# A change to a kernel

A Trainium2 kernel in Tile. Each change is traced through the code before it is run; then its result is given, and at the end why.

## The inputs

From the reference program:

~~~python
D_MODEL = 1024
BATCH = 1
SEQ = 256
DEPTH = 2
RWKV_HEADS = 8
RWKV_HEAD_DIM = 64
RWKV_WIDTH = RWKV_HEADS * RWKV_HEAD_DIM
DECAY_LORA = 64
ICLR_LORA = 64
GATE_LORA = 128
RWKV_GN_EPS = 64e-5
RWKV_COLS = 3 * RWKV_WIDTH + DECAY_LORA + ICLR_LORA + GATE_LORA
RWKV_SPLITS = (RWKV_WIDTH, 2 * RWKV_WIDTH, 3 * RWKV_WIDTH, 3 * RWKV_WIDTH + DECAY_LORA, 3 * RWKV_WIDTH + DECAY_LORA + ICLR_LORA)
NSA_Q_HEADS = 8
NSA_KV_HEADS = 2
NSA_GROUP = NSA_Q_HEADS // NSA_KV_HEADS
NSA_HEAD_DIM = 64
NSA_WIDTH = NSA_Q_HEADS * NSA_HEAD_DIM
CMP_STRIDE = 16
CMP_BLOCK = 2 * CMP_STRIDE
CMP_HIDDEN = 256
SEL_BLOCK = 64
SEL_TOPK = 16
WINDOW = 512
Q_BLOCK = 128
FORCE_SCORE = 1e4
NEG_INF = -1e30
ROPE_THETA = 500000.0
ROPE_DIM = NSA_HEAD_DIM // 4
KV_COLS = 6 * NSA_KV_HEADS * NSA_HEAD_DIM
NSA_GATE_COLS = 3 * NSA_Q_HEADS
MERGE_COLS = 2 * D_MODEL
IN_COLS = RWKV_COLS + NSA_WIDTH + KV_COLS + NSA_GATE_COLS + MERGE_COLS
N_EXPERTS = 16
N_GROUPS = 4
TOP_K = 2
D_EXPERT = 512
~~~

The reference program's inputs, by name, type and shape:

~~~text
x: float32 [1, 256, 1024]
c: float32 [1, 1024]
w_ada: float32 [2, 1024, 6144]
b_ada: float32 [2, 6144]
norm_g: float32 [2, 2, 1024]
w_in: float32 [2, 1024, 5144]
b_in: float32 [2, 5144]
rwkv_mu: float32 [2, 1792]
rwkv_w0: float32 [2, 512]
rwkv_w2: float32 [2, 64, 512]
rwkv_a0: float32 [2, 512]
rwkv_a2: float32 [2, 64, 512]
rwkv_g2: float32 [2, 128, 512]
rwkv_k_k: float32 [2, 512]
rwkv_k_a: float32 [2, 512]
rwkv_r_k: float32 [2, 8, 64]
rwkv_gn_g: float32 [2, 512]
rwkv_gn_b: float32 [2, 512]
qk_norm_g: float32 [2, 4, 64]
cmp_pos: float32 [2, 2, 32, 64]
cmp_w1: float32 [2, 2, 2048, 256]
cmp_w2: float32 [2, 2, 256, 64]
w_up_rwkv: float32 [2, 512, 1024]
w_up_nsa: float32 [2, 512, 1024]
w_out: float32 [2, 1024, 1024]
router_w: float32 [1024, 16]
router_b: float32 [16]
exp_w_gate: float32 [2, 16, 1024, 512]
exp_w_up: float32 [2, 16, 1024, 512]
exp_w_down: float32 [2, 16, 512, 1024]
~~~

## The kernel

This version passes the check below. Parts that the changes do not touch are left out, as marked.

~~~python
import itertools
import math
from contextlib import ExitStack, contextmanager
import numpy as np
import concourse.bass as bass
import concourse.tile as tile
from concourse import mybir
from concourse._compat import with_exitstack
F32 = mybir.dt.float32
F32R = mybir.dt.float32r
I32 = mybir.dt.int32
AF = mybir.ActivationFunctionType
ALU = mybir.AluOpType
AX = mybir.AxisListType
T = 256
D = 1024
# ... lines 17 to 25 stand in the diff
K = dict(mlo=0, olo=0, at='a', pt='a', ss='v', ch=0, kp='v', bon='p', al='v', ysq='p', ya='p', yc='v', tha='p', ar='p', m='v', rsq='a', rope='p', ps=(2, 2, 2, 1, 1), mab=(0, 0, 0))
MS, MP, MQ = K["mab"]
XB = 4
SQV = 0
DUM = 0
RA_N, RB_N, RC_N, RE_N = 3, 5, 7, 2
NEG = -1e30
TINY = float(np.finfo(np.float32).tiny)
DEC = 0.5 * math.exp(-0.5)
GELU_C = math.sqrt(2.0 / math.pi)
MAGIC = float(0x5F3759DF)
# ... lines 37 to 44 stand in the diff
R_B, R_G = 0, 1304
NR = 1304 + 256
M_WA, M_G2, M_C2, M_CP, M_WG = 0, 512, 1024, 1280, 1312
NM = 1312 + 192
def _rope(pos):
    inv = np.power(np.float32(500000.0), -np.arange(8, dtype=np.float32) * np.float32(2.0) / np.float32(16))
    ang = pos.astype(np.float32)[:, None] * inv[None, :].astype(np.float32)
    return np.cos(ang).astype(np.float32), np.sin(ang).astype(np.float32)
def _constants():
    m_, c = np.zeros((128, NC), np.float32), np.zeros((128, NR_), np.float32)
    p = np.arange(128)
    m_[:, C_ID:C_ID + 128] = np.eye(128)
    c[:, C_B64:C_B64 + 128] = p[:, None] // 64 == p[None, :] // 64
    m_[:, C_TRI:C_TRI + 128] = p[:, None] < p[None, :]
    s, t = (p % 64)[:, None], np.arange(64)[None, :]
# ... lines 60 to 62 left out
    c[:, C_AM + 128:C_AM + 256] = np.where(p[None, :] <= p[:, None], 0.0, NEG)
    n = np.arange(16)
    for qt in range(2):
        for g in range(2):
            m = np.full((128, 2, 16), NEG, np.float32)
            ok = (n[None, :] * 16 + 31 <= (qt * 128 + p)[:, None]) & (n[None, :] < 15)
            m[:, g, :] = np.where(ok, 0.0, NEG)
# ... lines 70 to 72 left out
    for i, l in enumerate((8, 16, 32)):
        m = (s // (2 * l) == t // (2 * l)) & ((s // l) % 2 == 0) & ((t // l) % 2 == 1)
        c[:, C_LM + 64 * i:C_LM + 64 * i + 64] = m
    c[:, C_BM:C_BM + 8] = s // 8 == np.arange(8)[None, :]
    c[:, C_DJ:C_DJ + 8] = (p % 8)[:, None] == np.arange(8)[None, :]
# ... lines 78 to 83 stand in the diff
    co, si = _rope(np.arange(16) * 16 + 31)
    c[:32, C_CC:C_CC + 8] = np.tile(co, (2, 1))
    c[:32, C_CS:C_CS + 8] = np.tile(si, (2, 1))
    c[:, C_ST:C_ST + 32] = (p % 32)[:, None] == np.arange(32)[None, :]
    c[:, C_RI] = p >= 31
    c[:, C_RI + 1] = 1.0
    return np.concatenate([m_, c], axis=1)
@with_exitstack
def tile_trunk(ctx: ExitStack, tc: tile.TileContext, a: dict, layers=L, dump=None):
    nc = tc.nc
    ve, ac, po, pe, sp = nc.vector, nc.scalar, nc.gpsimd, nc.tensor, nc.sync
    dump = dump or (lambda *x: None)
    cst = ctx.enter_context(tc.tile_pool(name="cst", bufs=1))
    ringa = ctx.enter_context(tc.tile_pool(name="ringa", bufs=RA_N, reuse_waits="tile"))
    ringd = ctx.enter_context(tc.tile_pool(name="ringd", bufs=1, reuse_waits="tile"))
    lay = ctx.enter_context(tc.tile_pool(name="lay", bufs=1))
    tn = ctx.enter_context(tc.tile_pool(name="tn", bufs=2))
    phase = {}
    def psum_phase(name, **bufs):
# ... lines 103 to 105 left out
        phase["pool"] = phase["stack"].enter_context(
            tc.tile_pool(name="ps" + name, bufs=2, space=bass.MemoryType.PSUM, reuse_waits="tile"))
        phase["bufs"] = bufs
    def ps(tag):
        return phase["pool"].tile([128, 512], F32, name="ps_" + tag, tag=tag, bufs=phase["bufs"][tag])
    C = cst.tile([128, NC], F32, name="C")
    ac.dma_start(C[:, 0:128], a["cst"][:, 0:128])
    ident = C[:, C_ID:C_ID + 128]
    ones = cst.tile([128, 128], F32, name="ones")
    ve.memset(ones, 1.0)
# ... lines 116 to 118 left out
    rw = cst.tile([128, NK * NE + NE], F32, name="rw")
    @contextmanager
    def later(n):
        tc.cur_priority += n
        yield
        tc.cur_priority -= n
    def load(name, *idx, pool=None):
        w = (pool or ringa).tile([128, 2048], F32, name="w", tag="w")
        src = a[name]
        for i in idx:
            src = src[i]
        sp.dma_start(w, src)
        return w
    def rsqrt_n(x, n, pool, parts=128):
        it = pool.tile([128, n], I32, name="rs_i", tag=f"rs_i{n}", bufs=2)[:parts]
        h = pool.tile([128, n], F32, name="rs_h", tag=f"rs_h{n}", bufs=2)[:parts]
        t = pool.tile([128, n], F32, name="rs_t", tag=f"rs_t{n}", bufs=2)[:parts]
        ve.tensor_scalar(it, x.bitcast(I32), 1, None, op0=ALU.logical_shift_right)
# ... lines 137 to 172 left out
        ve.tensor_scalar(cs, cs, 0.5, 0.5, op0=ALU.mult, op1=ALU.add)
# ... lines 174 to 185 left out
        for tt in range(2):
# ... lines 187 to 201 left out
        for tt in range(2):
# ... lines 203 to 211 left out
    def split(hi, lo, x, e=ve):
        ac.activation(hi, x, AF.Copy)
        e.tensor_sub(lo, x, hi.bitcast(F32))
    def split_w(pool, w, e=ve):
        wh, wl = [pool.tile([128, NK, 128], F32R, name=f"w2{i}", tag=f"w2{i}") for i in range(2)]
# ... lines 217 to 223 left out
    persist = {}
# ... lines 225 to 234 left out
    with tc.tile_pool(name="start", bufs=8, reuse_waits="tile") as start:
        csx = start.tile([128, NK, 32], F32, name="csx", tag="csx", bufs=1)
        ve.tensor_copy(csx, bc(cs.unsqueeze(2), [128, NK, 32]))
        part = start.tile([128, 1], F32, name="part", tag="part", bufs=1)
        ve.memset(part, 1.0 / 32)
        for ci in range(4):
            p = ps("mm")
# ... lines 242 to 254 left out
    for l in range(layers):
# ... lines 256 to 261 left out
        hT = lay.tile([128, NK, T + 1], F32, name="hT", tag="hT")
# ... lines 263 to 266 left out
        R = lay.tile([128, NR_], F32, name="R", tag="R")
# ... lines 268 to 288 left out
        win = persist.pop("win", {})
        def wcol(ci, l=l, win=win):
# ... lines 291 to 295 left out
        RP = ExitStack()
        rk3 = RP.enter_context(tc.tile_pool(name=f"ri{l}", bufs=1, reuse_waits="tile", side="right"))
        rk2 = RP.enter_context(tc.tile_pool(name=f"rk{l}", bufs=1, reuse_waits="tile", side="right"))
        RQ = ExitStack()
        rk1 = RQ.enter_context(tc.tile_pool(name=f"rp{l}", bufs=1, reuse_waits="tile"))
        def rt(shape, name, bufs=1, dt=F32):
            return (rk3 if name in ("Xs", "TT", "Tm", "Al") else rk2).tile([128] + shape, dt, name=name, tag=name, bufs=bufs)
        def rp(shape, name, bufs=1, dt=F32):
            return rk1.tile([128] + shape, dt, name=name, tag=name, bufs=bufs)
        def proj(col, j, out):
            ci, o = col
            w = wcol(ci)
            p = ps("mm")
# ... lines 309 to 321 left out
        crow = lay.tile([128, D], F32, name="crow", tag="crow")
        sp.dma_start(crow, a["c"].to_broadcast([128, D]))
        for i in range(4):
            t = rt([4, 64], "Xs", 2).rearrange("p c n -> p (c n)")
            part = crow[:, 256 * i:256 * i + 256]
# ... lines 327 to 335 left out
        ac.activation(sgl, x13, AF.Tanh, scale=0.5)
        ve.tensor_scalar(sgl, sgl, 0.5, 0.5, op0=ALU.mult, op1=ALU.add)
# ... lines 338 to 348 left out
        def channels(p):
            cols = [((2 + 3 * p + i) // 2, 128 * ((2 + 3 * p + i) % 2)) for i in range(3)]
# ... lines 351 to 355 left out
        def prep(p):
# ... lines 357 to 412 left out
            rkp = rp([T], "iG")
# ... lines 414 to 446 left out
        def inverse(p, AR, AT, RB, SC, UV, bkt, GP, gT, bon):
            heads = [slice(64 * h, 64 * h + 64) for h in range(2)]
            def products(p, x, y):
                for c in range(4):
                    for s in heads:
                        pe.matmul(p[s, c * 64:c * 64 + 64], lhsT=x[s, c, :], rhs=y(s, c), start=True, stop=True,
                                  skip_group_check=True)
                return p[:, 0:256].rearrange("p (c n) -> p c n", c=4)
            def turned(x):
                p = products(ps("rw"), x, lambda s, c: ident[s, s])
# ... lines 457 to 467 left out
            pab = ps("rw")
# ... lines 469 to 471 left out
            X = rt([4, 8], "X", 2)
# ... lines 473 to 477 left out
            TT = rt([4, 64], "TT", 2)
# ... lines 479 to 481 left out
            for li in range(3):
                Al = rt([4, 64], "Al", 2)
                ENG[K["al"]].tensor_mul(Al, AT, R[:, C_LM + 64 * li:C_LM + 64 * li + 64].unsqueeze(1).to_broadcast([128, 4, 64]))
                px = products(ps("rw"), Al, lambda s, c: Tm[s, c, :])
                Xs = rt([4, 64], "Xs", 2)
                ac.activation(Xs, px, AF.Copy)
                p2 = products(ps("rw"), Xs, lambda s, c: TT[s, c, :])
                TTn = rt([4, 64], "TT", 2) if li < 2 else TTd
                ve.tensor_sub(TTn, TT, p2)
                TT = TTn
# ... lines 492 to 494 left out
        def chain(p, TTd, AR, AT, RB, SC, UV, bkt, GP, gT, bon):
# ... lines 496 to 498 left out
            for c in range(4):
                for h in range(2):
                    s = slice(64 * h, 64 * h + 64)
                    pe.matmul(pR[s, c * 64:c * 64 + 64], lhsT=SC[:, c, s], rhs=UV[:, c, s], start=(c == 0), stop=(c == 0),
                              skip_group_check=True)
                if c:
                    pe.matmul(pR[:, c * 64:c * 64 + 64], lhsT=AR[:, c, 0:128], rhs=S, start=False, stop=True,
                              skip_group_check=True)
# ... lines 507 to 523 left out
                if c < 3:
                    for h in range(2):
                        s = slice(64 * h, 64 * h + 64)
                        pe.matmul(pS[s, 0:64], lhsT=bkt[:, c, s], rhs=UV[:, c, s], start=True, stop=True,
                                  skip_group_check=True)
# ... lines 529 to 538 left out
                if c:
                    pe.matmul(pY[:, c * 64:c * 64 + 64], lhsT=AR[:, c, 128:256], rhs=S, start=False, stop=True,
                              skip_group_check=True)
# ... lines 542 to 582 left out
        def nt(shape, name, bufs=1, dt=F32, pool=None):
# ... lines 584 to 620 left out
            p = ps("mm")
# ... lines 622 to 624 left out
            p = ps("mm")
# ... lines 626 to 650 left out
            p = ps("mm")
# ... lines 652 to 664 left out
            ph = ps("mm")
# ... lines 666 to 762 left out
        def nt(shape, name, bufs=1, dt=F32):
# ... lines 764 to 802 left out
        for g in range(2):
            E = []
            for qt in range(2):
# ... lines 806 to 811 left out
                    p = ps("rw" if r % 2 else "tr")
# ... lines 813 to 828 left out
                for r in range(4):
                    for b in range(2):
                        if K["ss"] == "a" or (K["ss"] == "x" and b):
                            ac.activation(S_[:, r, b, 0:n], S_[:, r, b, 0:n], AF.Copy, scale=sm_[:, r, b:b + 1])
# ... lines 833 to 836 left out
            for hp in range(2):
# ... lines 838 to 840 left out
                for i in range(2):
                    r = 2 * hp + i
                    PT = PTs[:, 768 * i:768 * i + 768].rearrange("p (b n) -> p b n", b=2)
                    for b in range(2):
                        p = ps("rw" if b else "tr")
                        pe.transpose(p[:, 0:128], E[0][:, r, b, 0:128], ident)
                        pe.transpose(p[:, 128:256], E[1][:, r, b, 0:128], ident)
                        pe.transpose(p[:, 256:384], E[1][:, r, b, 128:256], ident)
# ... lines 849 to 851 left out
                for b in range(2):
                    for i in range(2):
                        pe.matmul(po_[64 * i:64 * i + 64, 0:256], lhsT=VS[:, 0, b, 64 * g:64 * g + 64],
                                  rhs=pts[i][:, b, 0:256], start=(b == 0), stop=False, skip_group_check=True)
                    for i in range(2):
                        pe.matmul(po_[64 * i:64 * i + 64, 128:256], lhsT=VS[:, 1, b, 64 * g:64 * g + 64],
                                  rhs=pts[i][:, b, 256:384], start=False, stop=False, skip_group_check=True)
                for i in range(2):
                    pe.matmul(po_[64 * i:64 * i + 64, 0:256], lhsT=VC[:, 2 * hp + i, :], rhs=PcT[:, g, :],
                              start=False, stop=True, skip_group_check=True)
                ac.activation(ybT[:, 2 * g + hp, :], po_[:, 0:256], AF.Copy)
        dump(f"yb{l}", ybT)
        merges(16, h2)
        while todo:
# ... lines 866 to 869 left out
        E_ = ExitStack()
        ringb = E_.enter_context(tc.tile_pool(name=f"ringb{l}", bufs=RB_N, reuse_waits="tile", side="right"))
        bg = E_.enter_context(tc.tile_pool(name=f"bg{l}", bufs=1, reuse_waits="tile", side="right"))
        U = ExitStack()
        wsp = U.enter_context(tc.tile_pool(name=f"wsu{l}", bufs=2, reuse_waits="tile", side="right"))
        mm_ = U.enter_context(tc.tile_pool(name=f"mm{l}", bufs=1, reuse_waits="tile", side="right"))
        mx_ = P.enter_context(tc.tile_pool(name=f"mx{l}", bufs=1, reuse_waits="tile"))
        y2, m2 = [[p_.tile([128, NK, T], F32R, name=f"{n}2{i}") for i in range(2)] for n, p_ in (("y", mx_), ("m", mm_))]
        ms_ = lay.tile([128, 1024], F32, name="ms_", tag="hT")
        gmh = tn.tile([128, NK], F32, name="gmh", tag="gmh")
# ... lines 880 to 893 stand in the diff
        for j in range(NK):
            p = ps("mm")
            w2 = [wsp.tile([128, NK, 128], F32R, name=f"w2{i}", tag=f"w2{i}") for i in range(2)]
            for i in range(2):
                ks = slice(4 * i, 4 * i + 4)
# ... lines 899 to 901 left out
            ve.scalar_tensor_tensor(m1, mth[:, 2 * j, :], 1.0, p[:, 0:256], op0=ALU.add, op1=ALU.mult)
            ve.scalar_tensor_tensor(m, mth[:, 2 * j + 1, :], 1.0, p[:, 256:512], op0=ALU.add, op1=ALU.mult)
            ENG[K["m"]].tensor_add(m, m, m1)
            split(m2[0][:, j, :], m2[1][:, j, :], m)
# ... lines 906 to 912 stand in the diff
        hs = hb[:, 0:512]
        rwg = hs[:, 0:128].rearrange("p (k e) -> p k e", e=NE)
        ve.tensor_mul(rwg, rw[:, 0:NK * NE].rearrange("p (k e) -> p k e", e=NE), bc(G2.unsqueeze(2), [128, NK, NE]))
        ht = bg.tile([128, 2, D], F32, name="ht", tag="ht")
        pL = ps("rc")
        for d in range(NK):
            pe.matmul(pL[0:16, 64:65], lhsT=rw[:, 16 * d:16 * d + 16], rhs=mod[:, 24 + d:25 + d], start=(d == 0),
                      stop=(d == NK - 1), skip_group_check=True)
        lg = tn.tile([128, 128], F32, name="lg", tag="nt1")
        ve.tensor_copy(lg[0:16], pL[0:16, 64:65].to_broadcast([16, 128]))
        pl = ps("tr")
        pe.transpose(pl[:, 0:16], lg[0:16], ident[0:16, 0:16])
        lb = lay.tile([128, 16], F32, name="lb", tag="lb")
        ac.activation(lb, pl[:, 0:16], AF.Copy)
        ss = tn.tile([128, 2, 4], F32, name="ss", tag="ss")
        for d in range(NK):
            w = wo[d // 2]
            p = ps("mm")
            mm3(p[:, 0:T], split_w(wsp, w[:, :, (d % 2) * 128:(d % 2) * 128 + 128], po if K["olo"] and d % K["olo"] == 2 else ve), m2)
            ve.scalar_tensor_tensor(xT[:, d, :], p[:, 0:T], gmh[:, d:d + 1], xT[:, d, :], op0=ALU.mult, op1=ALU.add)
            if d % 2:
                p = ps("tr")
                for i in range(2):
                    for tt in range(2):
                        pe.transpose(p[:, tt * 256 + i * 128:tt * 256 + i * 128 + 128],
                                     xT[:, d - 1 + i, tt * 128:tt * 128 + 128], ident)
                junk = [tn.tile([128, T], F32, name="nt1", tag="nt1") for _ in range(2)]
# ... lines 940 to 946 left out
                ac.activation(ht[:, :, d * 128 - 128:d * 128 + 128], p.rearrange("p (a n) -> p a n", a=2), AF.Copy)
            for tt in range(2):
                pe.matmul(pL[:, 16 * tt:16 * tt + 16], lhsT=xT[:, d, tt * 128:tt * 128 + 128], rhs=rwg[:, d, :],
                          start=(d == 0 and tt == 0), stop=(d == NK - 1), skip_group_check=True)
# ... lines 951 to 953 left out
        def mt(shape, name, bufs=1, dt=F32):
            return mo.tile([128] + shape, dt, name=name, tag=name, bufs=bufs)
        gfh = mt([NK], "gfh")
        ve.tensor_scalar(gfh, mod[:, 40:48], 0.5, None, op0=ALU.mult)
        ms = tn.tile([128, 2], F32, name="ms", tag="ms")
        ve.tensor_reduce(ms, ss, axis=AX.X, op=ALU.add)
        ve.tensor_scalar(ms, ms, 1.0 / D, 1e-6, op0=ALU.mult, op1=ALU.add)
        rs = rsqrt(ms, 2, tn)
        rs2 = rsqrt(ms, 2, tn)
        sco = mt([2, 16], "sco")
# ... lines 964 to 969 stand in the diff
        g8 = ssc.rearrange("p a (g i) -> p (a g) i", i=4)
        pr6 = hs[:, 160:208].rearrange("p (a b) -> p a b", b=6)
        ve.tensor_add(pr6[:, :, 0:3], g8[:, :, 0:3], g8[:, :, 1:4])
        ve.tensor_add(pr6[:, :, 3:5], g8[:, :, 0:2], g8[:, :, 2:4])
        ve.tensor_add(pr6[:, :, 5:6], g8[:, :, 0:1], g8[:, :, 3:4])
        gs = hs[:, 208:216].rearrange("p (a b) -> p a b", b=4)
        ve.tensor_reduce(gs.rearrange("p a g -> p (a g)"), pr6, axis=AX.X, op=ALU.max)
        hsTs = [hb[:, o:o + 4 * n].rearrange("p (f s) -> p f s", f=4) for o, n in ((512, 128), (1024, 64))]
        scr = hb[:, 512:1024]
        def ranks(x, m, name):
            xi, xj = x.unsqueeze(3).to_broadcast([128, m, 4, 4]), x.unsqueeze(2).to_broadcast([128, m, 4, 4])
            o = 32 * (m - 2)
            gt, eq = [scr[:, o + i * 16 * m:o + (i + 1) * 16 * m].rearrange("p (m i j) -> p m i j", m=m, i=4) for i in range(2)]
            ve.tensor_tensor(gt, xj, xi, op=ALU.is_gt)
            ve.tensor_tensor(eq, xj, xi, op=ALU.is_equal)
            low = C[:, C_LOW:C_LOW + 16].rearrange("p (i j) -> p i j", i=4).unsqueeze(1).to_broadcast([128, m, 4, 4])
            ve.tensor_mul(eq, eq, low)
            ve.tensor_add(gt, gt, eq)
            r = hs[:, 384 + 8 * (m - 2):384 + 8 * (m - 2) + 4 * m].rearrange("p (m i) -> p m i", i=4)
            ve.tensor_reduce(r, gt, axis=AX.X, op=ALU.add)
            return r
        gr = ranks(gs, 2, "g")
        ve.tensor_scalar(gr, gr, 0.0, None, op0=ALU.is_equal)
        er = ranks(g8, 8, "e")
        sel = mt([2, 16], "sel")
        s8 = sel.rearrange("p a (g i) -> p (a g) i", i=4)
        ve.tensor_scalar(s8, er, 1.5, None, op0=ALU.is_lt)
        ve.tensor_mul(s8, s8, gr.rearrange("p a g -> p (a g)").unsqueeze(2).to_broadcast([128, 8, 4]))
        wt = mt([2, 16], "wt")
        ve.tensor_mul(wt, sco, sel)
        wsum = mt([2], "wsum")
# ... lines 1001 to 1078 stand in the diff
                ac.activation(h[:, o], p_g[:, o], AF.Tanh, scale=0.5)
                ve.scalar_tensor_tensor(h[:, o], h[:, o], 1.0, p_g[:, o], op0=ALU.add, op1=ALU.mult)
                ve.scalar_tensor_tensor(h[:, o], p_u[:, o], sw, h[:, o], op0=ALU.mult, op1=ALU.mult)
        def turn(h, parts, hsT):
            for i in range(2):
                p = ps("tr")
                for f in range(2):
                    pe.transpose(p[:, f * parts:f * parts + parts], h[:, 256 * i + f * 128:256 * i + f * 128 + 128],
                                 ident[0:parts, 0:parts])
                ac.activation(hsT[:, 2 * i:2 * i + 2].rearrange("p f s -> p (f s)"), p[:, 0:2 * parts], AF.Copy)
        def scatter(p, cols, pss=None, store=False):
            split(ys[:, 0], ys[:, 1], p)
            for j in range(0, len(cols), 2):
                p = ps("rw")
                for i, (d, o, ohT) in enumerate(cols[j:j + 2]):
                    for n in range(2):
                        pe.matmul(p[:, i * 256:i * 256 + 256], lhsT=ys[:, n, o:o + 128], rhs=ohT, start=(n == 0), stop=(n == 1),
                                  skip_group_check=True)
                for i, (d, o, ohT) in enumerate(cols[j:j + 2]):
                    ve.scalar_tensor_tensor(xT[:, d, :], p[:, i * 256:i * 256 + 256], gfh[:, d:d + 1], xT[:, d, :],
                                            op0=ALU.mult, op1=ALU.add)
                    if store:
# ... lines 1101 to 1192 stand in the diff
                scatter(p2[n], [(d, 128 * (d % 4), ohTs[i % 2]) for d in range(4 * n, 4 * n + 4)], pss,
                        last and l + 1 == layers)
            if pss is not None:
                persist["pr"] = rs_rows(norm_rs(pss))
        E_.close()
        if l + 1 < layers:
            psum_phase(f"A{l + 1}", **dict(zip(("mm", "tr", "rw", "sq", "rc"), K["ps"])))
        dump(f"xo{l}", xT)
    phase["stack"].close()
def _layout(inp):
    f = {k: np.asarray(v) for k, v in inp.items()}
# ... lines 1204 to 1207 left out
    vec, rows, mis, win, cmpw, up, out = [], [], [], [], [], [], []
    for l in range(L):
        b = f["b_in"][l]
        bm = b[3096:].reshape(2, 8, 128).transpose(1, 0, 2).reshape(16, 128)
        vec.append(np.concatenate([
# ... lines 1213 to 1215 left out
            col(f["c"][0], 8)], axis=1))
        rows.append(np.concatenate([b[2304:3072], b[1792:2304], b[3072:3096], f["qk_norm_g"][l].reshape(-1)]))
        w = f["w_in"][l]
        r_, k_, v_ = w[:, 0:512], w[:, 512:1024], w[:, 1024:1536]
        cols = [w[:, 1536:1792]]
        for p in range(4):
            cols += [z[:, p * 128:p * 128 + 128] for z in (r_, k_, v_)]
        cols += [w[:, 2304:3072], w[:, 1792:2304], w[:, 3096:].reshape(D, 2, 8, 128).transpose(0, 2, 1, 3).reshape(D, 2048)]
        win.append(np.concatenate(cols, axis=1).reshape(NK, 128, 20, 256).transpose(2, 1, 0, 3).reshape(20, 128, 2048))
        mis.append(np.concatenate([
            np.concatenate([f["rwkv_w2"][l], f["rwkv_a2"][l]], axis=0), f["rwkv_g2"][l],
            f["cmp_w2"][l].reshape(2, 2, 128, 64).transpose(2, 0, 1, 3).reshape(128, 256),
            f["cmp_pos"][l].reshape(2, 16, 128).transpose(2, 0, 1).reshape(128, 32),
            w[:, 3072:3096].reshape(NK, 128, 24).transpose(1, 0, 2).reshape(128, 192)], axis=1))
        cmpw.append(f["cmp_w1"][l].reshape(2, 2, 8, 128, 256).transpose(0, 1, 3, 2, 4).reshape(2, 2, 128, 2048))
        up.append(np.stack([f[n][l].reshape(4, 128, 2, 512)[:, :, h].transpose(1, 0, 2).reshape(128, 2048)
                            for h in range(2) for n in ("w_up_rwkv", "w_up_nsa")]))
        out.append(f["w_out"][l].reshape(NK, 128, 4, 256).transpose(2, 1, 0, 3).reshape(4, 128, 2048))
    r["vec"], r["row"], r["mis"], r["win"] = (np.stack(z) for z in (vec, rows, mis, win))
    r["cmp"], r["up"], r["out"] = (np.stack(z) for z in (cmpw, up, out))
    r["ada0"] = f["w_ada"][0, :, 0:2048].reshape(2, 4, 128, 4, 512).transpose(3, 0, 2, 1, 4).reshape(4, 2, 128, 2048)
    r["ada"] = f["w_ada"].reshape(L, D, 12, 2, 2, 128).transpose(0, 2, 3, 5, 4, 1).reshape(L, 12, 2, 128, 2048)
    r["c"] = f["c"]
    r["router"] = np.concatenate([f["router_w"].reshape(NK, 128, NE).transpose(1, 0, 2).reshape(128, NK * NE),
                                  np.broadcast_to(f["router_b"], (128, NE))], axis=1)
    r["exp"] = np.stack([f["exp_w_gate"].reshape(L, NE, 2, 4, 128, 512).transpose(0, 1, 2, 4, 3, 5).reshape(L, NE, 2, 128, 2048),
                         f["exp_w_up"].reshape(L, NE, 2, 4, 128, 512).transpose(0, 1, 2, 4, 3, 5).reshape(L, NE, 2, 128, 2048),
                         f["exp_w_down"].reshape(L, NE, 2, 2, 128, D).transpose(0, 1, 2, 4, 3, 5).reshape(L, NE, 2, 128, 2048)],
                        axis=2)
# ... lines 1245 to 1260 left out
~~~

## The check

Each version is built for the chip and then run in the instruction-level simulator with its race detector on. The run must end, and the outputs must be finite and agree with the reference within bounds. A version can fail by a data race, a semaphore race, a deadlock, NaN or inf, wrong values, a read of memory that it has not written, or a refusal by the build. The simulator fills memory that was never written with NaN and refuses most reads of bytes that still belong to an earlier tile. Tile gives a tile its slot at its first write; tiles of one tag take their slots in the order in which the code first writes them, while other ready work may be reordered; a deadlock over slots is found when the kernel is built.

## Change 1, to the kernel above

~~~diff
--- before.py
+++ after.py
@@ -17,9 +17,9 @@
 L = 2
 NK = D // 128
 NE = 16
-NPAIR = NE // 2
-ORDER = (0, 1, 6, 7, 2, 3, 4, 5)
-CAP = 64
+FIRST = (4, 5, 12, 13)
+CAPS = (32,) * 5 + (64,) * 6 + (96,)
+UNITS = (((0, 32), (1, 32), (2, 32), (3, 32)), ((11, 96), (4, 32)), ((5, 64), (6, 64)), ((7, 64), (8, 64)), ((9, 64), (10, 64)))
 LATER = 0
 PW = (2,)
 STEPS = "x0 p0 x1 p1 a i0 a i1 a k c0 a b x2 p2 h0 a i2 a c1 a x3 h1 p3 i3 a a q0 z c2 c3 q1 q2 q3 m6 r"
@@ -37,8 +37,8 @@
 V_ADA, V_NG, V_BIN, V_MU, V_W0, V_A0, V_KK, V_KA, V_RK, V_GNG, V_GNB, V_BM, V_C = (
     0, 48, 64, 78, 92, 96, 100, 104, 108, 112, 116, 120, 136)
 NV = 144
-C_ID, C_TRI, C_IO, C_LOW = 0, 128, 256, 512
-NC = 528
+C_ID, C_TRI, C_IO, C_LOW, C_KEY = 0, 128, 256, 512, 528
+NC = 544
 C_B64, C_SM, C_AM, C_CM, C_B8, C_LM, C_BM, C_DJ, C_RM, C_COS, C_SIN, C_CC, C_CS, C_RI, C_ST = (
     0, 128, 384, 640, 768, 896, 1088, 1096, 1104, 1360, 1376, 1392, 1400, 1408, 1410)
 NR_ = 1442
@@ -78,6 +78,7 @@
     m_[:, C_IO:C_IO + 256] = np.arange(256)[None, :]
     c[:, C_RM:C_RM + 256] = (np.arange(256) % 64 > 0)[None, :]
     m_[:, C_LOW:C_LOW + 16] = (np.arange(4)[None, :] < np.arange(4)[:, None]).reshape(1, 16)
+    m_[:, C_KEY:C_KEY + 16] = np.arange(16) + 16384.0 * np.isin(np.arange(16), FIRST)
     co, si = _rope(np.arange(T))
     c[:, C_COS:C_COS + 16] = co.reshape(2, 128, 8).transpose(1, 0, 2).reshape(128, 16)
     c[:, C_SIN:C_SIN + 16] = si.reshape(2, 128, 8).transpose(1, 0, 2).reshape(128, 16)
@@ -880,14 +881,26 @@
         ve.tensor_scalar(gmh, mod[:, 16:24], 0.5, None, op0=ALU.mult)
         wu = [load("up", l, i, pool=ringb).rearrange("p (k n) -> p k n", k=4) for i in range(4)]
         wo = [load("wout", l, q, pool=ringb).rearrange("p (k n) -> p k n", k=NK) for q in range(4)]
-        chunks = [(2 * q + e, m, r) for q in ORDER for m in range(3) for r in range(2) for e in range(2)]
-        loaded = {}
+        units = [[(FIRST[0], 64), (FIRST[1], 64)], [(FIRST[2], 64), (FIRST[3], 64)]]
+        units += [[(("s", q), n) for q, n in u] for u in UNITS]
+        chunks = [(e, m, r) for u in units for m in range(3) for r in range(2) for e, n in u]
+        loaded, places_, done = {}, {}, [0]
         slots = []
-        def fetch(upto):
-            while len(loaded) < min(upto, len(chunks)):
+        def expert(e):
+            if isinstance(e, int):
+                return e
+            if e not in places_:
+                q = e[1]
+                places_[e] = nc.values_load(order[0:1, q:q + 1], engines=(mybir.EngineType.SP,), min_val=0, max_val=NE - 1)
+            return places_[e]
+        def fetch(n=0):
+            done[0] += n
+            while len(loaded) < min(done[0] + len(slots), len(chunks)):
                 i = len(loaded)
-                c = chunks[i]
-                loaded[c] = load("exp", l, *c, pool=slots[i % len(slots)])
+                e, m, r = chunks[i]
+                w = slots[i % len(slots)].tile([128, 2048], F32, name="w", tag="w")
+                sp.dma_start(w, a["exp"][l, expert(e), m, r])
+                loaded[chunks[i]] = w
         for k in range(4):
             split(y2[0][:, k, :], y2[1][:, k, :], yaT[:, k, :])
             split(y2[0][:, 4 + k, :], y2[1][:, 4 + k, :], ybT[:, k, :])
@@ -906,7 +919,7 @@
         P.close()
         ringc = E_.enter_context(tc.tile_pool(name=f"ringc{l}", bufs=RC_N, reuse_waits="tile"))
         slots += [ringa] * RA_N + [ringd] + [ringc] * RC_N + [ringb] * RB_N
-        fetch(len(slots))
+        fetch()
         G2 = lay.tile([128, NK], F32, name="G2", tag="G2")
         ve.scalar_tensor_tensor(G2, mod[:, 32:40], 1.0, v[:, V_NG + 8:V_NG + 16], op0=ALU.add, op1=ALU.mult)
         hb = lay.tile([128, 1280], F32, name="hb", tag="R")
@@ -964,6 +977,11 @@
         for tt in range(2):
             ve.scalar_tensor_tensor(sco[:, tt], pL[:, 16 * tt:16 * tt + 16], rs[:, tt:tt + 1], lb, op0=ALU.mult, op1=ALU.add)
         ac.activation(sco, sco, AF.Tanh, scale=0.5)
+        hth = mt([2, D], "hth", dt=F32R)
+        htl = lay.tile([128, NK, T + 1], F32R, name="htl", tag="hT").rearrange("p k t -> p (k t)")[:, 0:2 * D].rearrange(
+            "p (a n) -> p a n", a=2)
+        for tt in range(2):
+            ac.activation(hth[:, tt], ht[:, tt], AF.Copy, scale=rs2[:, tt:tt + 1])
         ve.tensor_scalar(sco, sco, 0.5, 0.5, op0=ALU.mult, op1=ALU.add)
         ssc = hs[:, 128:160].rearrange("p (a b) -> p a b", b=16)
         ve.tensor_add(ssc, sco, rw[:, 128:144].unsqueeze(1).to_broadcast([128, 2, 16]))
@@ -1001,78 +1019,81 @@
         ve.tensor_reduce(wsum, wt, axis=AX.X, op=ALU.add)
         ve.reciprocal(wsum, wsum)
         ve.tensor_mul(wt, wt, wsum.unsqueeze(2).to_broadcast([128, 2, 16]))
-        hth = mt([2, D], "hth", dt=F32R)
-        htl = lay.tile([128, NK, T + 1], F32R, name="htl", tag="hT").rearrange("p k t -> p (k t)")[:, 0:2 * D].rearrange(
-            "p (a n) -> p a n", a=2)
-        for tt in range(2):
-            ac.activation(hth[:, tt], ht[:, tt], AF.Copy, scale=rs2[:, tt:tt + 1])
-        ac.activation(ht[:, 0], ht[:, 0], AF.Copy, scale=rs2[:, 0:1])
-        po.tensor_sub(htl[:, 0], ht[:, 0], hth[:, 0].bitcast(F32))
-        ve.scalar_tensor_tensor(htl[:, 1, 0:512], ht[:, 1, 0:512], rs2[:, 1:2], hth[:, 1, 0:512].bitcast(F32), op0=ALU.mult,
-                                op1=ALU.subtract)
-        ac.activation(ht[:, 1, 512:], ht[:, 1, 512:], AF.Copy, scale=rs2[:, 1:2])
-        po.tensor_sub(htl[:, 1, 512:], ht[:, 1, 512:], hth[:, 1, 512:].bitcast(F32))
-        if DUM:
-            pd = ps("rw")
-            for _ in range(DUM):
-                pe.matmul(pd[:, 0:128], lhsT=ones, rhs=ones, start=True, stop=True, skip_group_check=True)
         pC = ps("tr")
         tri = C[:, C_TRI:C_TRI + 128]
         pe.matmul(pC[:, 0:32], lhsT=tri, rhs=sel.rearrange("p a e -> p (a e)"), start=True, stop=False, skip_group_check=True)
         pe.matmul(pC[:, 16:32], lhsT=ones, rhs=sel[:, 0, :], start=False, stop=True, skip_group_check=True)
+        for tt in range(2):
+            ve.scalar_tensor_tensor(htl[:, tt], ht[:, tt], rs2[:, tt:tt + 1], hth[:, tt].bitcast(F32), op0=ALU.mult,
+                                    op1=ALU.subtract)
         both = hs[:, 216:232]
         ve.tensor_add(both, sel[:, 0, :], sel[:, 1, :])
         pe.matmul(pC[:, 32:48], lhsT=ones, rhs=both, start=True, stop=True, skip_group_check=True)
         rkp = mt([2, 16], "rkp")
         ve.scalar_tensor_tensor(rkp, pC[:, 0:32].rearrange("p (a e) -> p a e", a=2), 1.0, sel, op0=ALU.add, op1=ALU.mult)
         ve.tensor_scalar(rkp, rkp, -1.0, None, op0=ALU.add)
-        cmx = hs[:, 232:240]
-        ve.tensor_reduce(cmx, pC[:, 32:48].rearrange("p (q e) -> p q e", e=2), axis=AX.X, op=ALU.max)
-        cni = mt([24], "cni", dt=I32)
-        ve.tensor_copy(cni[:, 0:16], pC[:, 32:48])
-        ve.tensor_copy(cni[:, 16:24], cmx)
-        cnt = [nc.values_load(cni[0:1, 16 + q:17 + q], min_val=0, max_val=T) for q in range(NPAIR)]
+        num = mt([16], "num")
+        ve.tensor_copy(num, pC[:, 32:48])
         psum_phase(f"M{l}", mm=4, tr=2, rw=2)
-        OH = mt([2, 256], "OH", dt=F32R)
-        OWs = [x[:, 0:256].rearrange("p (a e s) -> p a e s", a=2, e=2) for x in (hs, scr)]
-        ohTs, ohTx = [mt([T], f"ohT{i}", dt=F32R) for i in range(2)], OH
+        ohTs = [mt([T], f"ohT{i}", dt=F32R) for i in range(2)]
         sws = [mt([1], f"sw{i}") for i in range(3)]
         ys = lay.tile([128, 2, 512], F32R, name="ys", tag="crow")
         xeA = mt([NK, T], "xeA")
         xeB = bg.tile([128, 2, D], F32, name="xeB", tag="ht").rearrange("p a n -> p (a n)").rearrange("p (k t) -> p k t", k=NK)
         xes = [xeA, xeB]
         iota = C[:, C_IO:C_IO + 256]
-        def gather(xe):
+        def gather(OH, xe, n=T):
             for kq in range(4):
                 p = ps("rw")
                 for k in range(2):
                     kk_ = 2 * kq + k
                     for i, h in enumerate((hth, htl)):
                         for tt in range(2):
-                            pe.matmul(p[:, k * 256:k * 256 + 256], lhsT=h[:, tt, kk_ * 128:kk_ * 128 + 128], rhs=OH[:, tt],
+                            pe.matmul(p[:, k * 256:k * 256 + n], lhsT=h[:, tt, kk_ * 128:kk_ * 128 + 128], rhs=OH[:, tt, 0:n],
                                       start=(i == 0 and tt == 0), stop=(i == 1 and tt == 1), skip_group_check=True)
                 for k in range(2):
                     kk_ = 2 * kq + k
-                    ac.activation(xe[:, kk_, 0:T], p[:, k * 256:k * 256 + 256], AF.Identity, scale=G2[:, kk_:kk_ + 1],
+                    ac.activation(xe[:, kk_, 0:n], p[:, k * 256:k * 256 + n], AF.Identity, scale=G2[:, kk_:kk_ + 1],
                                   bias=mod[:, 24 + kk_:25 + kk_])
-        def gather4(e0, xe):
-            for tt in range(2):
-                ve.tensor_tensor(OH[:, tt].rearrange("p (e s) -> p e s", e=4),
-                                 iota[:, 0:64].unsqueeze(1).to_broadcast([128, 4, 64]),
-                                 rkp[:, tt, e0:e0 + 4].unsqueeze(2).to_broadcast([128, 4, 64]), op=ALU.is_equal)
-            gather(xe)
-        def places(cols, sw, put, OW):
-            for tt in range(2):
-                for i, (e, s0) in enumerate(cols):
-                    ve.tensor_scalar(OW[:, tt, i], iota[:, s0:s0 + 64], rkp[:, tt, e:e + 1], wt[:, tt, e:e + 1],
-                                     op0=ALU.is_equal, op1=ALU.mult)
+        def first(x, i):
+            return x.rearrange("p t (a e) -> p t a e", a=2)[:, :, i, 4:6]
+        def blocks_of(i):
+            if i < 2:
+                return [(first(rkp, i), first(wt, i), 2, 64)]
+            u = UNITS[i - 2]
+            if len({n for _, n in u}) == 1:
+                q, n = u[0]
+                return [(srt[:, 0:2, q:q + len(u)], srt[:, 2:4, q:q + len(u)], len(u), n)]
+            return [(srt[:, 0:2, q:q + 1], srt[:, 2:4, q:q + 1], 1, n) for q, n in u]
+        OHs = {}
+        def pick(us, xe):
+            OH = mt([2, 256], "OH", 1, F32R)
+            o = 0
+            for i in us:
+                OHs[i] = OH[:, :, o:o + 128]
+                for rk, _, m, n in blocks_of(i):
+                    out = OH[:, :, o:o + m * n].rearrange("p t (e s) -> p t e s", e=m)
+                    ve.tensor_tensor(out, iota[:, 0:n].unsqueeze(1).unsqueeze(1).to_broadcast([128, 2, m, n]),
+                                     rk.unsqueeze(3).to_broadcast([128, 2, m, n]), op=ALU.is_equal)
+                    o += m * n
+            gather(OH, xe, o)
+        def spread(OW, sw, put):
             pw = ps("tr")
             for tt in range(2):
-                pe.transpose(pw[:, tt * 128:tt * 128 + 128], OW[:, tt].rearrange("p e s -> p (e s)"), ident)
+                pe.transpose(pw[:, tt * 128:tt * 128 + 128], OW[:, tt], ident)
             if sw is not None:
                 ve.tensor_reduce(sw, pw[:, 0:T], axis=AX.X, op=ALU.add)
             for out, sl in put:
                 ve.tensor_scalar(out, pw[sl, 0:T], 0.0, None, op0=ALU.is_gt)
+        def prepare(i):
+            OW = mt([2, 128], "OW")
+            o = 0
+            for _, w, m, n in blocks_of(i):
+                ve.tensor_mul(OW[:, :, o:o + m * n].rearrange("p t (e s) -> p t e s", e=m),
+                              OHs[i][:, :, o:o + m * n].bitcast(F32).rearrange("p t (e s) -> p t e s", e=m),
+                              w.unsqueeze(3).to_broadcast([128, 2, m, n]))
+                o += m * n
+            spread(OW, sws[i % 2], ((ohTs[i % 2], slice(0, 128)),))
         def gated(p_g, p_u, sw, h):
             for i in range(2):
                 o = slice(256 * i, 256 * i + 256)
@@ -1101,92 +1122,123 @@
                         sp.dma_start(a["out"][:, d, :], xT[:, d, :])
                     if pss is not None:
                         sumsq(pss, d, xes[0][:, d, :])
+        def lanes(i):
+            o = 0
+            for e, n in units[i]:
+                for w in (64,) if n == 64 else (32,) * (n // 32):
+                    yield e, o, w
+                    o += w
         def hidden(i):
-            e0, xe = 2 * ORDER[i], xes[(i // 2) % 2]
+            xe = xes[(i // 2) % 2]
             pg, pu = ps("mm"), ps("mm")
             for m, p in ((0, pg), (1, pu)):
-                for k in range(NK):
-                    for e in range(2):
-                        w = loaded[e0 + e, m, k // 4].rearrange("p (k n) -> p k n", k=4)
-                        o = 128 * (i % 2) + 64 * e
-                        pe.matmul(p[64 * e:64 * e + 64, :], lhsT=xe[:, k, o:o + 64], rhs=w[:, k % 4, :],
-                                  start=(k == 0), stop=(k == NK - 1), skip_group_check=True)
+                for r in range(2):
+                    for k in range(4 * r, 4 * r + 4):
+                        for e, o, n in lanes(i):
+                            w = loaded[e, m, r].rearrange("p (k n) -> p k n", k=4)
+                            x = 128 * (i % 2) + o
+                            pe.matmul(p[o:o + n, :], lhsT=xe[:, k, x:x + n], rhs=w[:, k % 4, :],
+                                      start=(k == 0), stop=(k == NK - 1), skip_group_check=True)
+                    fetch(len(units[i]))
             gated(pg, pu, sws[i % 2], hs)
         def down(i, hsT):
-            e0 = 2 * ORDER[i]
             p2 = [ps("mm"), ps("mm")]
-            for r, n, g, e in itertools.product(range(2), repeat=4):
-                w = loaded[e0 + e, 2, r].rearrange("p (k n) -> p k n", k=2)
-                pe.matmul(p2[n][64 * e:64 * e + 64, :], lhsT=hsT[:, 2 * r + g, 64 * e:64 * e + 64],
-                          rhs=w[:, g, n * 512:n * 512 + 512], start=(r + g == 0), stop=(r + g == 2), skip_group_check=True)
+            for r in range(2):
+                for g, n in itertools.product(range(2), repeat=2):
+                    for e, o, m in lanes(i):
+                        w = loaded[e, 2, r].rearrange("p (k n) -> p k n", k=2)
+                        pe.matmul(p2[n][o:o + m, :], lhsT=hsT[:, 2 * r + g, o:o + m],
+                                  rhs=w[:, g, n * 512:n * 512 + 512], start=(r + g == 0), stop=(r + g == 2), skip_group_check=True)
+                fetch(len(units[i]))
             return p2
         lo, hi = slice(0, 64), slice(64, 128)
-        def block_hidden(e, b, wl, xe, hsT):
-            places(((e, 64 * b), (e, 64 * b)), sws[2], (), OWs[1])
-            p = ps("mm")
-            for k in range(NK):
-                for m in range(2):
-                    w = wl[m, k // 4].rearrange("p (k n) -> p k n", k=4)
-                    pe.matmul(p[64 * m:64 * m + 64, :], lhsT=xe[:, k, 64 * b:64 * b + 64], rhs=w[:, k % 4, :],
-                              start=(k == 0), stop=(k == NK - 1), skip_group_check=True)
-            gated(p[0:64], p[64:128], sws[2][0:64], scr[0:64])
-            turn(scr[0:64], 64, hsT)
-        def block_down(e, b, wl, hsT):
-            po.memset(ohTx.bitcast(F32), 0.0)
-            places(((e, 64 * b), (e, 64 * b)), None, ((ohTx[lo, 0], lo), (ohTx[hi, 1], hi)), OWs[1])
-            p = ps("mm")
-            for f in range(4):
-                w = wl[2, f // 2].rearrange("p (k n) -> p k n", k=2)
-                for m in range(2):
-                    pe.matmul(p[64 * m:64 * m + 64, :], lhsT=hsT[:, f, :], rhs=w[:, f % 2, 512 * m:512 * m + 512],
-                              start=(f == 0), stop=(f == 3), skip_group_check=True)
-            scatter(p, [(d, 128 * (d % 4), ohTx[:, d // 4]) for d in range(NK)])
-        def extra(i, xe, part, again=False):
-            with tc.If(cnt[ORDER[i]] > CAP):
-                for j in range(2):
-                    e = 2 * ORDER[i] + j
-                    n = nc.values_load(cni[0:1, e:e + 1], min_val=0, max_val=T)
-                    with tc.If(n > CAP):
-                        wl = {(m, r): load("exp", l, e, m, r, pool=ringb if m or r else ringc) if again else loaded[e, m, r]
-                              for m in range(3) for r in range(2)}
-                        if part != 1 or again:
+        def rest(xe):
+            with tc.If(nc.values_load(over[0:1, 16:17], min_val=0, max_val=T) > 0):
+                rk2 = mt([2, 16], "rk2")
+                ve.tensor_sub(rk2, rkp, cap.unsqueeze(1).to_broadcast([128, 2, 16]))
+                OW = scr[:, 0:256].rearrange("p (a s) -> p a s", a=2)
+                for e in range(NE):
+                    n = nc.values_load(over[0:1, e:e + 1], min_val=0, max_val=T)
+                    with tc.If(n > 0):
+                        wl = {(m, r): load("exp", l, e, m, r, pool=ringc) for m in range(3) for r in range(2)}
+                        OH = mt([2, 256], "OH", 1, F32R)
+                        for tt in range(2):
+                            ve.tensor_scalar(OH[:, tt], iota, rk2[:, tt, e:e + 1], None, op0=ALU.is_equal)
+                        gather(OH, xe)
+                        def block(b):
                             for tt in range(2):
-                                ve.tensor_scalar(OH[:, tt], iota, rkp[:, tt, e:e + 1], None, op0=ALU.is_equal)
-                            gather(xe)
-                            with tc.If(n > 2 * CAP):
-                                for b in (2, 3):
-                                    block_hidden(e, b, wl, xe, hsTs[1])
-                                    block_down(e, b, wl, hsTs[1])
-                            block_hidden(e, 1, wl, xe, hsTs[1])
-                        if part or again:
-                            block_down(e, 1, wl, hsTs[1])
-        def prepare(i):
-            q = ORDER[i]
-            places(((2 * q, 0), (2 * q + 1, 0)), sws[i % 2], ((ohTs[i % 2], slice(0, 128)),), OWs[0])
+                                for i in range(2):
+                                    ve.tensor_scalar(OW[:, tt, 64 * i:64 * i + 64], iota[:, 64 * b:64 * b + 64], rk2[:, tt, e:e + 1],
+                                                     wt[:, tt, e:e + 1], op0=ALU.is_equal, op1=ALU.mult)
+                            ohTx = mt([2, T], "OH", 1, F32R)
+                            po.memset(ohTx.bitcast(F32), 0.0)
+                            spread(OW, sws[2], ((ohTx[lo, 0], lo), (ohTx[hi, 1], hi)))
+                            p = ps("mm")
+                            for k in range(NK):
+                                for m in range(2):
+                                    w = wl[m, k // 4].rearrange("p (k n) -> p k n", k=4)
+                                    pe.matmul(p[64 * m:64 * m + 64, :], lhsT=xe[:, k, 64 * b:64 * b + 64], rhs=w[:, k % 4, :],
+                                              start=(k == 0), stop=(k == NK - 1), skip_group_check=True)
+                            gated(p[0:64], p[64:128], sws[2][0:64], scr[0:64])
+                            turn(scr[0:64], 64, hsTs[1])
+                            p = ps("mm")
+                            for f in range(4):
+                                w = wl[2, f // 2].rearrange("p (k n) -> p k n", k=2)
+                                for m in range(2):
+                                    pe.matmul(p[64 * m:64 * m + 64, :], lhsT=hsTs[1][:, f, :], rhs=w[:, f % 2, 512 * m:512 * m + 512],
+                                              start=(f == 0), stop=(f == 3), skip_group_check=True)
+                            scatter(p, [(d, 128 * (d % 4), ohTx[:, d // 4]) for d in range(NK)])
+                        block(0)
+                        for b in range(1, 4):
+                            with tc.If(n > 64 * b):
+                                block(b)
+        def sort():
+            key = mt([16], "key")
+            ve.scalar_tensor_tensor(key, num, 16.0, C[:, C_KEY:C_KEY + 16], op0=ALU.mult, op1=ALU.add)
+            t = hb[:, 512:1280].rearrange("p (a b c) -> p a b c", a=4, b=12)
+            t2 = t.rearrange("p a b c -> p (a b c)")[:, 0:256].rearrange("p (a b) -> p a b", a=16)
+            ve.tensor_tensor(t2, key.unsqueeze(1).to_broadcast([128, 16, 16]), key.unsqueeze(2).to_broadcast([128, 16, 16]),
+                             op=ALU.is_lt)
+            rank = mt([16], "rank")
+            ve.tensor_reduce(rank, t2, axis=AX.X, op=ALU.add)
+            perm = hs[:, 128:320].rearrange("p (a b) -> p a b", a=12)
+            ve.tensor_tensor(perm, rank.unsqueeze(1).to_broadcast([128, 12, 16]),
+                             iota[:, 0:12].unsqueeze(2).to_broadcast([128, 12, 16]), op=ALU.is_equal)
+            ve.tensor_mul(t[:, 0], perm, iota[:, 0:16].unsqueeze(1).to_broadcast([128, 12, 16]))
+            ve.tensor_reduce(order_, t[:, 0], axis=AX.X, op=ALU.add)
+            ve.tensor_copy(order, order_)
+            for x, o in ((rkp, 0), (wt, 2)):
+                ve.tensor_mul(t[:, o:o + 2], x.unsqueeze(2).to_broadcast([128, 2, 12, 16]),
+                              perm.unsqueeze(1).to_broadcast([128, 2, 12, 16]))
+            ve.tensor_reduce(srt, t, axis=AX.X, op=ALU.add)
+            ve.tensor_scalar(cap, rank, 4.5, -32.0, op0=ALU.is_lt, op1=ALU.mult)
+            ve.tensor_scalar(key, rank, 11.0, 32.0, op0=ALU.is_equal, op1=ALU.mult)
+            ve.scalar_tensor_tensor(cap, cap, 64.0, key, op0=ALU.add, op1=ALU.add)
+            ve.tensor_sub(key, num, cap)
+            ve.tensor_scalar(key, key, 0.0, None, op0=ALU.max)
+            ve.tensor_copy(over[:, 0:16], key)
+            ve.tensor_reduce(rank[:, 0:1], key, axis=AX.X, op=ALU.max)
+            ve.tensor_copy(over[:, 16:17], rank[:, 0:1])
+        order_, srt, cap = mt([12], "order_"), mt([4, 12], "srt"), mt([16], "cap")
+        order, over = mt([12], "order", dt=I32), mt([17], "over", dt=I32)
         ringe = E_.enter_context(tc.tile_pool(name=f"ringe{l}", bufs=RE_N, reuse_waits="tile"))
         slots += [ringe] * RE_N
-        nring = len(slots)
-        fetch(nring)
-        gather4(2 * ORDER[0], xes[0])
+        fetch()
+        pick((0, 1), xes[0])
         prepare(0)
-        for i in range(NPAIR):
-            last = i == NPAIR - 1
-            other = xes[1 - (i // 2) % 2]
+        sort()
+        for i in range(len(units)):
+            last = i == len(units) - 1
             hidden(i)
-            fetch(12 * i + nring + 8 * (i == 0))
-            if i:
-                extra(i, other, 2)
-                fetch(12 * i + 8 + nring)
             if last:
-                extra(0, other, 0, again=True)
                 if l + 1 < layers:
                     persist["win"] = {ci: load("win", l + 1, ci).rearrange("p (k n) -> p k n", k=NK) for ci in range(RA_N)}
+                rest(xes[1 - (i // 2) % 2])
             turn(hs, 128, hsTs[0])
             p2 = down(i, hsTs[0])
-            fetch(12 * i + 12 + nring)
             if not last:
                 if i % 2:
-                    gather4(2 * ORDER[i + 1], other)
+                    pick([j for j in (i + 1, i + 2) if j < len(units)], xes[((i + 1) // 2) % 2])
                 prepare(i + 1)
             pss = ps("mm") if last and l + 1 < layers else None
             for n in range(2):
~~~

### Trace

1. The hunks in order.
 - Constants: `FIRST`, `CAPS` and `UNITS` replace `NPAIR`, `ORDER` and `CAP`.
 - `C_KEY` adds 16 columns to `C`, 64 bytes per partition. `_constants` fills them.
 - The chunk list goes by units. `expert` loads a register from `order`. `fetch` counts consumed chunks and takes tiles of tag `w` from `slots`.
 - First fetch: `fetch()` instead of `fetch(len(slots))`.
 - `hth` and `htl` are allocated earlier, with `hth` written before the routing. `htl` is written by `ve` after the `pC` matmuls.
 - `cni` and `cnt` go. `num`, `key`, `rank`, `order`, `srt`, `cap` and `over` come, in `mt`. `OH` and `OW` become `mt` tags.
 - `pick`, `spread` and `prepare` replace `gather4` and `places`.
 - `lanes` cuts PSUM outputs into 32 or 64 partitions. `hidden` and `down` fetch as they go.
 - `rest` replaces `extra`. It runs once, in the last unit, after the `win` loads, and loads six tiles per expert from `ringc`.

2. Chunk count. `units` holds seven entries of 2, 2, 4, 2, 2, 2 and 2 experts, which is 16. Each expert has 3 × 2 chunks, so there are 96. `NK = 8` and six 2048-column tiles per expert agree with `exp`, whose layout has three matrices of two halves.

3. Slots. `slots` is ringa at 0-2, ringd at 3, ringc at 4-10, ringb at 11-15, then ringe at 16-17: 3+1+7+5 = 16, later 18. First `fetch()`: `done[0]` is 0, so chunks 0 to 15 load, all with integer experts because the first 24 chunks belong to `FIRST`. The second loads 16 and 17 into ringe. Does any call meet `order` before it exists? Chunk 24 is the first with `("s", 0)`. It needs `done[0] + 18 > 24`, so `done[0] = 8`, at the end of `hidden(0)`. `sort()` stands before that loop and ends in `ve.tensor_copy(order, order_)`. Closed.

4. Reuse in the middle. At a call, the newest chunk is `done + 17`, and it takes the slot of chunk `done - 1`, already read in code order. For unit 2, four experts are consumed per (m, r), `fetch(4)`, and 18 chunks stay ahead. Closed.

5. Lanes. `UNITS[0]` gives outputs at partitions 0, 32, 64 and 96, 32 wide. `((11, 96), (4, 32))` gives 0, 32, 64 for sorted place 11 and 96 for place 4. The pairs of 64 give 0 and 64. The Trainium skill's TensorE page asks that an output start at 0, 32, 64 or 96. Each lane covers whole quadrants, so `start=(k == 0)` clears only that lane's own bits in the bank, by the PSUM page's zero region of bank × quadrants written. Legal and sound.

6. Routing values. `first(rkp, i)` takes a = i, e = 4 to 5, so experts 4, 5 and 12, 13, as `FIRST`. `key` is 16 × count + index, plus 16384 for `FIRST`. The largest other value is 16 × 256 + 15 = 4111, so `FIRST` ranks 12 to 15. `rank[e]` counts smaller keys and is distinct. `cap` is 32 below rank 5, 64 from 5 to 10, 96 at 11 and 64 from 12, which matches `CAPS` and the 64 of `FIRST`. `t` is 4 × 12 × 16 = 768 columns of `hb[:, 512:1280]`, exactly its width. All four rows of `t` are written by o = 0 and o = 2 before the reduce into `srt`. `hs[:, 128:320]` holds dead router scratch by then.

7. `OH` with one buffer. `pick((0, 1))` serves `prepare(0)` and `prepare(1)`. `pick` at i = 1 serves 2 and 3, at i = 3 serves 4 and 5, and at i = 5 serves 6. Each next first write of tag `OH` comes after the last `prepare` that reads the former. In `rest`, `OH` is read by `gather` before `ohTx` takes the slot. Closed.

8. Space. `OW` adds 1024 bytes and the other new small tiles under 1 KiB, less `cni`. The total cannot be formed from the printed lines.

9. The tail. At i = 6, `hidden(6)` has fetched all 96 chunks. The last unit's chunks are 84 to 95: m = 0 is 84-87, m = 1 is 88-91, m = 2 is 92-95. Positions modulo 18: 90, 91, 92 are 0, 1, 2 (ringa); 93 is 3 (ringd); 94 and 95 are 4 and 5 (ringc). The chunks at ringc positions 6 to 10 are 78 to 82. All of them belong to unit 5 (72 to 83), whose `down` is past. So ringc has five free slots and two that hold 94 and 95, whose readers are the r = 1 matmuls of `down(6)`, which stands after `rest`.

10. What does `rest` need from ringc? The line is `wl = {(m, r): load("exp", l, e, m, r, pool=ringc) for m in range(3) for r in range(2)}`: six tiles, tag `w`. Five find slots. The sixth, `wl[2, 1]`, needs either 94 or 95 released, or one of its own five.
 - Its own five: `block` is called for b = 0 and, under `tc.If(n > 64 * b)`, for 1 to 3. Every block reads `wl[0, 0]` to `wl[1, 1]` in the gate and up loop, and `wl[2, 0]` at f = 0, 1. `block(0)` itself reads `wl[2, 1]` at f = 2. So none of the five is released until a later block, and that block follows `block(0)`, which waits for the sixth.
 - 94 and 95: can `down(6)` be moved ahead of `rest`? Its `hsT` is `hsTs[0]`, which is `hb[:, 512:1024]`, written by `turn(hs, 128, hsTs[0])` after `rest`. `rest` writes `OW = scr[:, 0:256]` and `scr[0:64]` in the same `scr = hb[:, 512:1024]`. The write of `turn` must follow those accesses, so `down(6)` must follow `rest`. A `tc.If` is also scheduled as one unit, with nothing interleaved.
 The sixth load waits for a release that can only come after the block that needs the load. That is a cycle, whatever the counts are, since slots are given at build.

11. Comparison with the removed code: `pool=ringb if m or r else ringc` put five tiles in ringb, whose chunks 83 to 87 had all been read by then, and one in ringc, where five slots were free. That choice respected 94 and 95; the new single `pool=ringc` does not.

12. A second place: the `win` loads now stand before `rest`, and the third ringa tile needs chunk 92's slot, which `down(6)` reads after `rest`. In the old text the conditional stood before these loads. If the conditional also bounds what may pass it, this is a like cycle in layer 0. The printed lines do not settle whether that load may move past it, so it is only a possible fault, while step 10 needs no such move.

13. Remaining accesses: `over` is written in full, 16 columns and column 16, in `sort` before its register loads; `num` is copied out of `pC` before the phase changes; `ys` and `xes` keep their use. No build refusal on an operand was found.

14. Weighing: values, lanes and the fetch ring hold up. The certain fault is the sixth ringc tile of `rest` against the two live chunks 94 and 95, with seven buffers where eight would be held. It is met when slots are allocated at build, in layer 0. Forecast: a deadlock over slots. The main doubt is the space sum of step 8, which could refuse the build earlier.

Verdict before the run: it deadlocks (chance of passing: 6 in 100).

### Result

The version deadlocked.

~~~text
DeadlockException: Deadlock detected!
Tile R_11723 (needed by I-11766, InstDMACopy from kernel.py::321) is waiting for a slot of tag 'R' (without tag= or offset=, a tile's tag is its name) of pool 'lay' (bufs=1); all of that tag's slots are held by hb_3438.
Tile w_5099 (needed by I-5100, InstDMACopy from kernel.py::131) is waiting for a slot of tag 'w' (without tag= or offset=, a tile's tag is its name) of pool 'ringa' (bufs=3); all of that tag's slots are held by w_4914, w_5095, w_5097.
Tile w_5133 (needed by I-5115, BassTileConditionalBlock from kernel.py::1156) is waiting for a slot of tag 'w' (without tag= or offset=, a tile's tag is its name) of pool 'ringc0' (bufs=7); only 2 of that tag's slots are held (by w_4926, w_4928), but this control-flow block can't start until as many are free as its body uses.
Tile crow_11768 (needed by I-11769, InstDMACopy from kernel.py::324) is waiting for a slot of tag 'crow' (without tag= or offset=, a tile's tag is its name) of pool 'lay' (bufs=1); all of that tag's slots are held by ys_3822.
Tile w_12115 (needed by I-12116, InstDMACopy from kernel.py::131) is waiting for a slot of tag 'w' (without tag= or offset=, a tile's tag is its name) of pool 'ringd' (bufs=1); all of that tag's slots are held by w_4916.
If the tiles on a line above must be live at the same time, raise bufs= for their tag or give some of them another tag.
  line 1308, in kernel: with tile.TileContext(nc) as tc:
~~~

## Trying a fix

Step 10 found this fault: `w_5133` is a tile of `rest`, whose conditional block cannot start while `w_4926` and `w_4928`, chunks 94 and 95, leave five of the seven slots of `ringc0` free. The six loads need slots whose readers precede `rest`: `ringb` and `ringe`.

~~~diff
--- before.py
+++ after.py
@@ -1161,5 +1161,5 @@
                     n = nc.values_load(over[0:1, e:e + 1], min_val=0, max_val=T)
                     with tc.If(n > 0):
-                        wl = {(m, r): load("exp", l, e, m, r, pool=ringc) for m in range(3) for r in range(2)}
+                        wl = {(m, r): load("exp", l, e, m, r, pool=ringb if m or r else ringe) for m in range(3) for r in range(2)}
                         OH = mt([2, 256], "OH", 1, F32R)
                         for tt in range(2):
~~~

Five tiles go to `ringb`, whose slots last held chunks 83 to 87, and one to `ringe`, which held 88 and 89. All these are read by the end of `hidden(6)`, so both pools are wholly free. The main risk is the third `win` load, `w_5099`, before `rest`: it waits for chunk 92. The block was reported as waiting only for slots, so it should not depend on that load. Values and races not yet run remain a doubt. Chance of passing: 77 in 100.

The patched version passed the check.

The run confirms that the block can start once its six tiles come from `ringb` and `ringe`. It also shows that the third `win` load before `rest` is no cycle by itself, since it stayed where it was. The patch cures the fault and gives up no part of the change. Which chunks `w_4926` and `w_4928` are is ring arithmetic, not print. The patched version was not run on a chip.

## Why change 1 failed

The rule comes from the message: a control-flow block "can't start until as many are free as its body uses". A conditional's loads therefore need slots whose last readers stand before it or can be moved ahead of it. Here the two held tiles are read in `down(6)`, which cannot pass the block because `turn` rewrites the columns that the block uses as `scr`.

The kernel before the change was protected by `pool=ringb if m or r else ringc`: one tile of each expert came from the pool with the live chunks.

On a chip. The build stops while the instructions are being ordered, so no program exists and nothing reaches a chip.

The trace in hindsight. The forecast was right. Steps 9 and 10 decided it.

Three details are false, and none touches the verdict. Step 1 says that `OH` becomes an `mt` tag, but it was one before the change. (Its summary is also loose in two places: a `prepare` stood in the kernel before the change, and the third `pC` matmul follows the writes of `htl`.) Step 3 says that `sort()` ends in `ve.tensor_copy(order, order_)`; that line stands in its middle, and its last line writes `over[:, 16:17]`, though `order` is still written before the loop. Step 9 credits `hidden(6)` with the fetch of all 96 chunks; the last ones are loaded in `hidden(5)`, once `done[0]` is 78. Step 10 told the fault as a sixth load that waits inside the block; the message puts the wait before the block starts, with the same two tiles held.

Step 12 left the `win` load open. The patched version keeps it before `rest` and passes, so it is not a cycle by itself: its wait in the message followed from the stalled block. The space doubt of step 8 is settled too, since the patched version keeps every pool and tile size of the change and passes the check.

To carry over. When a change moves a conditional, its loads or the tiles live around it, count for each ring the slots that the body uses in all, not only at once, against the buffers not held by tiles whose last readers stand after the conditional and cannot be moved ahead of it. A load written before the conditional, outside it and into a ring that its body does not use, may wait past it: here that closed no cycle.
